# A change to a kernel

A Trainium2 kernel in Tile. Each change is traced through the code before it is run; then its result is given, and at the end why.

## The inputs

From the reference program:

~~~python
D_MODEL = 1024
BATCH = 1
SEQ = 512
DEPTH = 2
N_A = DEPTH // 2
N_B = DEPTH - N_A
POOL_WINDOWS = (2, 4, 8, 16)
N_POOL_GROUPS = len(POOL_WINDOWS)
GROUP_CH = D_MODEL // N_POOL_GROUPS
HEAD_DIM = 64
N_Q_HEADS = D_MODEL // HEAD_DIM
N_KV_HEADS = 4
Q_PER_KV = N_Q_HEADS // N_KV_HEADS
WINDOW = 128
BLOCK = 128
ROPE_THETA = 10000.0
ATTN_SCALE = 1.0 / math.sqrt(HEAD_DIM)
NEG_INF = -1e30
D_FF = 2816
CONV_WIDTH = 3
RMS_EPS = 1e-6
N_MIXERS = 2
N_A_LAYERS = (DEPTH + 1) // 2
N_B_LAYERS = DEPTH // 2
NORM_EPS = 1e-5
D_FF_2 = 4 * D_MODEL
N_MOD = 6
S5_WIDTH = D_MODEL
S5_GROUP = 16
S5_GROUPS = S5_WIDTH // S5_GROUP
S5_STATE = 64
S5_CHUNK = 128
S5_DT_MIN = 0.001
S5_DT_MAX = 0.1
M2_D_INNER = 2 * D_MODEL
M2_HEADDIM = 64
M2_HEADS = M2_D_INNER // M2_HEADDIM
M2_GROUPS = 4
M2_HPG = M2_HEADS // M2_GROUPS
M2_STATE = 128
M2_CONV = 4
M2_CHUNK = 128
M2_CONV_DIM = M2_D_INNER + 2 * M2_GROUPS * M2_STATE
M2_IN_DIM = M2_D_INNER + M2_CONV_DIM + M2_HEADS
M2_DT_MIN = 0.001
def setup_inputs(seed=0):
    out = dict(first_inputs(seed))
    for name, value in second_inputs(seed + 1).items():
        if name != "x":
            out[name + "_2"] = value
    return out
def setup_inputs(seed=0):
    import zlib
    import numpy as np
    out = dict(_drawn_inputs(seed))
    spreads = {}
    factors = {'ffn_conv_b': 3.481,
     'norm_mix_g_2': 5.718,
     'norm_mlp_g_2': 3.869,
     's5_lambda_re_2': 64.0,
     's5_lambda_im_2': 64.0,
     's5_log_dt_2': 64.0,
     's5_b_re_2': 64.0,
     's5_b_im_2': 64.0,
     's5_c_re_2': 64.0,
     's5_c_im_2': 64.0,
     's5_b_glu_2': 8.0,
     'm2_conv_b_2': 43.194,
     'm2_d_2': 52.16,
     'm2_norm_g_2': 25.917}
    for name, (base, spread) in spreads.items():
        noise = np.random.default_rng([zlib.crc32(name.encode()), seed]).standard_normal(out[name].shape)
        drawn = base * np.exp(spread * noise) if base else spread * noise
        out[name] = jnp.asarray(drawn.astype(out[name].dtype))
    for name, factor in factors.items():
        out[name] = (out[name] * factor).astype(out[name].dtype)
    return out
~~~

## The kernel

This version passes the check below. Parts that the changes do not touch are left out, as marked.

~~~python
import math
from contextlib import ExitStack, contextmanager
import numpy as np
import concourse.bass as bass
import concourse.tile as tile
from concourse import mybir
from concourse._compat import with_exitstack
from concourse.masks import make_identity
F32 = mybir.dt.float32
F32R = mybir.dt.float32r
BF16 = mybir.dt.bfloat16
I32 = mybir.dt.int32
# ... lines 13 to 17 left out
P = 128
# ... lines 19 to 50 left out
def net_kernel(ctx: ExitStack, tc: tile.TileContext, I: dict, out: bass.AP, parts=ALL):
    nc = tc.nc
    V, A, G, T = nc.vector, nc.scalar, nc.gpsimd, nc.tensor
    cst = ctx.enter_context(tc.tile_pool(name="cst", bufs=1))
# ... lines 55 to 62 left out
    def nm(s):
        uid[0] += 1
        return f"{s}_{uid[0]}"
    def at(s="a", dt=F32):
        return ap.tile([P, S], dt, tag="a", name=nm(s))
    def tt(s="t", dt=F32):
        return tp.tile([P, S], dt, tag="t", name=nm(s))
# ... lines 70 to 75 left out
    ident = cst.tile([P, P], F32, name="ident")
    make_identity(nc, ident)
# ... lines 78 to 98 left out
    def load_vecs(tiles):
        rows = []
        for t0 in (P * t for t in tiles):
            t1 = min(t0 + P, nrow)
            rt = tt("rt")[:, :P]
            rows.append((t0, t1, rt))
            for name, n in VECS:
                o = voff[name]
                a, b = max(o, t0), min(o + n, t1)
                if a < b:
                    flat = I[name]
# ... lines 110 to 115 left out
        def turn():
            for t0, t1, rt in rows:
                pt = psmm()
                T.transpose(pt[:, :t1 - t0], rt[:t1 - t0, :], ident[:t1 - t0, :t1 - t0])
# ... lines 120 to 130 left out
    def load_x():
        with tc.tile_pool(name="xld", bufs=4) as xld:
            src = I["x"].rearrange("b (t p) d -> (b t) p d", p=P)
            xt = []
            for t in range(4):
                a = xld.tile([P, D], F32, tag="xld", name=nm("xld"))
                nc.sync.dma_start(a, src[t])
                xt.append(a)
            for k in range(KD):
                pt = psmm()
                for t in range(4):
                    T.transpose(pt[:, t * P:(t + 1) * P], xt[t][:, k * P:(k + 1) * P], ident)
                V.tensor_copy(xT[k], pt)
    def wchunk(src, perm=False, gain=None, small=False, later=None):
# ... lines 145 to 154 left out
        if gain is not None:
            for k in range(a):
                g = vc(gain[0], gain[1] + k)
                A.activation(r3(hi)[:, k], r3(st)[:, k], AF.Copy, scale=g)
# ... lines 159 to 164 left out
        def split_():
            A.activation(h_, s_, AF.Copy)
            V.tensor_tensor(l_, s_, f(h_), ALU.subtract)
        split_() if later is None else later.append(split_)
# ... lines 169 to 175 left out
    def mm3(ps, wh, wl, xh, xl, first, last):
        T.matmul(ps, wh, xh, start=first, stop=False)
        T.matmul(ps, wh, xl, start=False, stop=False)
        return T.matmul(ps, wl, xh, start=False, stop=last).ins
# ... lines 180 to 221 left out
    class Norm:
# ... lines 223 to 239 left out
        def rs(self, span, eps):
# ... lines 241 to 243 left out
            for j in range(nb):
                T.matmul(ps[:, j * P:(j + 1) * P], self.acc[:, a + j * P:a + (j + 1) * P], ones, start=True, stop=True)
# ... lines 246 to 248 left out
            dg = tt("dg")
            for j in range(nb):
                V.tensor_scalar(dg[:, j * P:(j + 1) * P], ident, sr[:, j:j + 1], None, ALU.mult)
            out = ps[:, 256:256 + (b - a)]
            for j in range(nb):
                T.matmul(out[:, j * P:(j + 1) * P], ones, dg[:, j * P:(j + 1) * P], start=True, stop=True)
            return out
    def split_to(hi, lo, src, span):
        ts = slice(*span)
        hi_ = A.activation(hi[:, ts], src, AF.Copy)
# ... lines 259 to 326 left out
    class PreScale(PreNorm):
# ... lines 328 to 337 left out
        def parts(self, span):
# ... lines 339 to 341 left out
            return (lambda k: A.activation(hi[k], xT[k][:, ts], AF.Copy, scale=g[k]),
                    lambda k: V.scalar_tensor_tensor(lo[k], xT[k][:, ts], g[k], f(hi[k]), ALU.mult, ALU.subtract))
        def run(self, span):
            if self.rs is None:
                self.rs = xp.tile([P, S], F32, tag="rsx", name=nm("rsx"))
            A.activation(self.rs[:, slice(*span)], self.norm.rs(span, self.eps), AF.Copy)
# ... lines 348 to 377 left out
    def vecmat(pool, W, ncb, col, done, perm=False, queue=nc.gpsimd):
        def total(parts, cb):
            ps = psn.tile([P, 512], F32, tag="n", name=nm("pn"))
            for j in range(3):
                for q in range(4):
                    T.matmul(ps[:, 4 * q + j:4 * q + j + 1], parts[j][:, q * P:(q + 1) * P], one16,
# ... lines 384 to 388 left out
        for cb in range(ncb):
# ... lines 390 to 408 left out
            for j in range(3):
                A.activation(pv[j], av, AF.Copy)
# ... lines 411 to 415 left out
    def ada_units(pool, i):
        if not cond_set:
            cond_set.append(True)
# ... lines 419 to 426 left out
        yield from vecmat(pool, I["ada_w_2"][i], 12, lambda k: cond[:, k:k + 1], done,
                          queue=nc.sync if i else nc.gpsimd)
        if i == 0 and s5_on:
            yield from vecmat(pool, I["s5_w_in_2"][0], 2, lambda k: md(0, 0, k),
                              lambda cb, sums: V.tensor_copy(s5c[:, 4 * cb:4 * cb + 4], sums), perm=True)
    def s5_tables(pool, dr):
# ... lines 433 to 436 left out
        yield from s5_powers(pool, dr, pr, pi, cr, ci, sg, far, near)
        yield
        vr, vi = (at("s5v").rearrange("p (t g) -> p t g", t=8) for _ in range(2))
        for s in range(8):
            A.activation(vr[:, s], pr[:, 7 - s], AF.Copy)
            A.activation(vi[:, s], pi[:, 7 - s], AF.Copy, scale=sg)
        mats = s5_mats(pool, dr, pr, pi, vr, vi, cr, ci, sg)
        next(mats)
        for n in range(8):
            yield from s5_phasors(dr, n, far, near)
# ... lines 447 to 450 left out
    def s5_powers(pool, dr, pr, pi, cr, ci, sg, far, near):
# ... lines 452 to 455 left out
        for src in (I["s5_lambda_re_2"], I["s5_lambda_im_2"]):
# ... lines 457 to 459 left out
            T.transpose(pp[:, :64], t.rearrange("g e p -> g (e p)"), ident[:64, :64])
            o = sm("lamT")
            V.tensor_copy(o, pp[:, :64])
            lam.append(o)
        lr, li = lam
        dt = sm("dt")
        nc.sync.dma_start(dt, I["s5_log_dt_2"].broadcast_to([P, 64]))
# ... lines 467 to 471 left out
        G.memset(sg[:64], -1.0)
        G.memset(sg[64:], 1.0)
# ... lines 474 to 482 left out
        A.activation(cm, th, AF.Sin, scale=0.5)
# ... lines 484 to 486 left out
        V.tensor_tensor(nr, er, cm, ALU.mult)
        V.tensor_tensor(ni, er, sn, ALU.mult)
        G.memset(pr[:, 0], 1.0)
        G.memset(pi[:, 0], 0.0)
        V.tensor_tensor(pr[:, 1], nr, er, ALU.add)
        V.tensor_copy(pi[:, 1], ni)
        V.scalar_tensor_tensor(nr, er, -1.0, nr, ALU.add, ALU.add)
        t1 = sm("t1")
        V.tensor_tensor(sc, lr, lr, ALU.mult)
        V.tensor_tensor(t1, li, li, ALU.mult)
        V.tensor_tensor(sc, sc, t1, ALU.add)
        V.reciprocal(sc, sc)
        V.tensor_tensor(cr, nr, lr, ALU.mult)
        V.tensor_tensor(t1, ni, li, ALU.mult)
        V.tensor_tensor(cr, cr, t1, ALU.add)
        V.tensor_tensor(cr, cr, sc, ALU.mult)
        V.tensor_tensor(ci, ni, lr, ALU.mult)
        V.tensor_tensor(t1, nr, li, ALU.mult)
        V.tensor_tensor(ci, ci, t1, ALU.subtract)
        V.tensor_tensor(ci, ci, sc, ALU.mult)
        V.tensor_scalar(ci, ci, sg, None, ALU.mult)
        def cmul(orr, oi, ar, ai, br, bi, tmp):
            V.tensor_tensor(orr, ar, br, ALU.mult)
            V.tensor_tensor(tmp, ai, bi, ALU.mult)
            V.tensor_tensor(orr, orr, tmp, ALU.subtract)
            V.tensor_tensor(oi, ar, bi, ALU.mult)
            V.tensor_tensor(tmp, ai, br, ALU.mult)
            V.tensor_tensor(oi, oi, tmp, ALU.add)
        yield
        for w in (1, 2, 4):
            o = slice(w + 1, 2 * w + 1)
            top = [a[:, w].unsqueeze(1).broadcast_to([P, w, 64]) for a in (pr, pi)]
            tmp = tt("cm")[:, :64 * w].rearrange("p (t g) -> p t g", t=w)
            cmul(pr[:, o], pi[:, o], pr[:, 1:w + 1], pi[:, 1:w + 1], *top, tmp)
            if w > 1:
                yield
        r8 = dr["r8"]
        V.tensor_scalar(r8, ea, 8.0, None, ALU.mult)
        exp_exact(r8, scr())
        yield
        er_, ei_ = sm("e1r"), sm("e1i")
        V.tensor_scalar(er_, cm, 1.0, None, ALU.add)
        V.tensor_scalar(ei_, sn, sg, None, ALU.mult)
        turn = er_, ei_
        free = iter([(sm("e2r"), sm("e2i")), (lr, li), (dt, th), (er, nr), (ni, sc), (er_, ei_), (cm, sn), (ea, t1)])
        def squared(z):
            o, t = next(free), tt("cm")[:, :64]
            V.tensor_tensor(o[0], z[0], z[0], ALU.mult)
            V.tensor_tensor(t, z[1], z[1], ALU.mult)
            V.tensor_tensor(o[0], o[0], t, ALU.subtract)
            V.scalar_tensor_tensor(o[1], z[0], 2.0, z[1], ALU.mult, ALU.mult)
            return o
        for _ in range(3):
            turn = squared(turn)
        yield
        for tab in (near, far):
            G.memset(tab[0][:, :, 0:1], 1.0)
            G.memset(tab[1][:, :, 0:1], 0.0)
            for w in (1, 2, 4):
                by = [a.unsqueeze(2).broadcast_to([P, 64, w]) for a in turn]
                tmp = tt("cm")[:, :64 * w].rearrange("p (g t) -> p g t", t=w)
                lo, up = slice(0, w), slice(w, 2 * w)
                cmul(tab[0][:, :, up], tab[1][:, :, up], tab[0][:, :, lo], tab[1][:, :, lo], *by, tmp)
                if tab is near or w < 4:
                    turn = squared(turn)
                yield
    def s5_phasors(dr, n, far, near):
        g8 = slice(8 * n, 8 * n + 8)
        wide = lambda t: t.rearrange("p (g a b) -> p g a b", g=8, a=8)
        fr, fi = (t[:, g8].unsqueeze(3).broadcast_to([P, 8, 8, 8]) for t in far)
        nr_, ni_ = (t[:, g8].unsqueeze(2).broadcast_to([P, 8, 8, 8]) for t in near)
        for i, (a, b, c, d, op) in enumerate(((fr, nr_, fi, ni_, ALU.subtract), (fr, ni_, fi, nr_, ALU.add))):
            o, t = tt("ph"), tt("ph")
            V.tensor_tensor(wide(o), a, b, ALU.mult)
            V.tensor_tensor(wide(t), c, d, ALU.mult)
            V.tensor_tensor(o, o, t, op)
            nc.gpsimd.dma_start(dr["tab"][n][:, 512 * i:512 * i + 512], o)
            yield
    def s5_mats(pool, dr, pr, pi, vr, vi, cr, ci, sg):
        zt = tt("s5z")[:, :P]
# ... lines 567 to 575 stand in the diff
        def load(gb):
            g8 = slice(8 * gb, 8 * gb + 8)
            bs = pool.tile([P, 2, 8, 16], F32, tag="bs", bufs=1, name=nm("bs"))
            for e, (u, v) in enumerate(((bre, bim), (bim, bre))):
                nc.gpsimd.dma_start(bs[:64, e], u[g8].rearrange("g p h -> p g h"))
                nc.gpsimd.dma_start(bs[64:, e], v[g8].rearrange("g p h -> p g h"))
            cs = pool.tile([P, 2, 2, 64], F32, tag="cs", bufs=1, name=nm("cs"))
            for e, (u, v) in enumerate(((cre, cim), (cim, cre))):
                nc.gpsimd.dma_start(cs[:, e, 0], u[g8].rearrange("g h p -> (g h) p"))
                nc.gpsimd.dma_start(cs[:, e, 1], v[g8].rearrange("g h p -> (g h) p"))
            return bs, cs
        nxt = load(0)
        yield
        for gb in range(8):
            g8 = slice(8 * gb, 8 * gb + 8)
            bs, cs = nxt
            pc = bgps[0]()
            for e in range(2):
                T.transpose(pc[:, e * P:(e + 1) * P], cs[:, e].rearrange("r a p -> r (a p)"), ident)
            cc = pool.tile([P, 2, 8, 16], F32, tag="cc", bufs=1, name=nm("cc"))
            v8 = lambda o: pc[:, o:o + P].rearrange("p (g h) -> p g h", g=8)
            V.tensor_scalar(cc[:, 0], v8(0), sg, -1.0, ALU.mult, ALU.mult)
            V.tensor_scalar(cc[:, 1], v8(P), -1.0, None, ALU.mult)
            b0 = pool.tile([P, 8, 16], F32, tag="b0", bufs=2, name=nm("b0"))
            b1 = pool.tile([P, 8, 16], F32, tag="b1", bufs=1, name=nm("b1"))
            tb = tt("tb")[:, :P].rearrange("p (g h) -> p g h", g=8)
            crb = cr[:, g8].unsqueeze(2).broadcast_to([P, 8, 16])
            cib = ci[:, g8].unsqueeze(2).broadcast_to([P, 8, 16])
            V.tensor_tensor(b0, bs[:, 0], crb, ALU.mult)
            V.tensor_tensor(tb, bs[:, 1], cib, ALU.mult)
            V.tensor_tensor(b0, b0, tb, ALU.add)
            V.tensor_tensor(b1, bs[:, 1], crb, ALU.mult)
            V.tensor_tensor(tb, bs[:, 0], cib, ALU.mult)
            V.tensor_tensor(b1, b1, tb, ALU.subtract)
            if gb < 7:
                nxt = load(gb + 1)
            yield
            for hf in range(2):
                g4 = slice(8 * gb + 4 * hf, 8 * gb + 4 * hf + 4)
                o4 = slice(4 * hf, 4 * hf + 4)
                wide = lambda t: t.rearrange("p (g t h) -> p g t h", g=4, t=8)
                cp = pool.tile([P, 4, 9, 16], F32, tag="cp", bufs=2, name=nm("cp"))
                tp8 = lambda a: a.unsqueeze(2).broadcast_to([P, 4, 8, 16])
                pw = lambda a: a[:, :, g4].rearrange("p t g -> p g t").unsqueeze(3).broadcast_to([P, 4, 8, 16])
                t = wide(tt("ct"))
                A.activation(cp[:, :, 0], cc[:, 0, o4], AF.Copy)
                V.tensor_tensor(cp[:, :, 1:], tp8(cc[:, 0, o4]), pw(pr[:, 1:]), ALU.mult)
                V.tensor_tensor(t, tp8(cc[:, 1, o4]), pw(pi[:, 1:]), ALU.mult)
                V.tensor_tensor(cp[:, :, 1:], cp[:, :, 1:], t, ALU.add)
                yield
                vp, t = wide(at("vp")), wide(tt("ct"))
# ... lines 627 to 660 stand in the diff
            tz = pool.tile([P, 8, P], F32, tag="tz", bufs=2, name=nm("tz"))
            for s in range(8):
                j = (8 - s) * 16
                nc.gpsimd.dma_start(tz[16 * s:16 * s + 16], dr["kflat"][g8, :, j:j + P].rearrange("g h j -> h g j"))
            yield
            th = pool.tile([P, 8, P], F32, tag="th", bufs=1, name=nm("th"))
            A.activation(th.rearrange("p g (h t) -> p g t h", h=16), tz.rearrange("p g (t h) -> p g t h", t=8), AF.Copy)
            nc.scalar.dma_start(dr["tab"][n][:, 3072:], th.rearrange("p g j -> p (g j)"))
            yield
    class Layer:
        def __init__(self, pre, load, head, body, tail, chain):
            self.pre, self.load, self.head, self.body, self.tail, self.chain = pre, load, head, body, tail, chain
    def seam(before, after):
        nxt = Norm()
        pre = after.pre(nxt)
        for hf in range(2):
            before.tail(hf, nxt)
            with tc.high_priority(offset=1500):
                before.chain(HALVES[hf], nxt, pre)
                if not pre.late:
                    pre.run(HALVES[hf])
        with tc.high_priority(offset=1500):
            if pre.late:
                pre.run(HALVES[0])
                pre.run(HALVES[1])
        after.load()
        after.head(0, pre)
        after.head(1, pre)
    no_bg = lambda n: None
    bg = [no_bg]
    bgps = [psmm]
    def pool_layer(fp):
        ft, sq, dh, dl, ch, xt, xr, band = [], Norm(), [], [], [], [], [], []
        S_ = {}
        ss = fp.tile([P, 8], F32, name="ss")
        rs = fp.tile([P, 4], F32, name="rstm")
        def start():
            A.activation(rs[:, 0:1], eps1, AF.Sqrt)
            src = I["x"].rearrange("b (t p) d -> (b t) p d", p=P)
            for t in range(4):
                a = [at("xld") for _ in range(2)]
                for hf in range(2):
                    nc.sync.dma_start(a[hf], src[t][:, hf * 512:(hf + 1) * 512])
                xt.append(a)
                if t == 1:
                    S_["turn"] = load_vecs((0,))
            line = Line()
            for gi in range(4):
                w = 2 << gi
                B = ht("band", F32)[:, :3 * P].rearrange("p (i t) -> p i t", i=3)
                band.append(B)
                own, nxt, fst = B[:, 0, :], B[:, 1, :], B[:, 2, :]
                keep = lambda a, d, base: line(G.affine_select(
                    a, a, pattern=[[d, P]], compare_op=ALU.is_ge, fill=0.0, base=base, channel_multiplier=-d))
                line(G.memset(B, 1.0 / w))
                keep(own, 1, 0)
                keep(own, -1, w - 1)
                keep(nxt, -1, w - 1 - P)
                for t in range(w - 1):
                    line(G.memset(fst[:, t:t + 1], 1.0 / (t + 1)))
                keep(fst, 1, 0)
                keep(fst, -1, w - 1)
            wv = I["pool_w"][0].rearrange("g (k p) n -> p (g k) n", p=P)
            for n in range(0, KD, 4):
                ch.append(wchunk(wv[:, n:n + 4, :], later=S_.setdefault("split", [])))
        def banded(hf):
            ho = HALVES[hf][0]
            line = S_.setdefault("line", Line())
            def less_token(gi):
                for o in (0, 2):
                    line(V.tensor_tensor(band[gi][:, o], band[gi][:, o], ident, ALU.subtract))
            if hf == 0:
                less_token(0)
            def stats(t):
                for i in range(2):
                    A.activation(tt("xq"), xt[t][i], AF.Square, accum_out=ss[:, 4 * i + t:4 * i + t + 1])
                line(V.tensor_tensor(ss[:, t:t + 1], ss[:, t:t + 1], ss[:, 4 + t:5 + t], ALU.add))
                A.activation(rs[:, t:t + 1], ss[:, t:t + 1], AF.Sqrt, bias=eps1, scale=1.0 / D)
                line(V.reciprocal(rs[:, t:t + 1], rs[:, t:t + 1]))
            for t in (2 * hf, 2 * hf + 1):
# ... lines 741 to 745 left out
                xr.append(a)
# ... lines 747 to 752 left out
            for k in range(KD):
# ... lines 754 to 756 left out
                for j in range(2):
                    t = 2 * hf + j
                    o = ps[:, j * P:(j + 1) * P]
                    T.matmul(o, xr[t][k // 4][:, kq], B[:, 2 if t == 0 else 0, :], start=True, stop=t == 0)
                    if t:
                        T.matmul(o, xr[t - 1][k // 4][:, kq], B[:, 1, :], start=False, stop=True)
                    pe = T.transpose(ps[:, 256 + j * P:256 + (j + 1) * P], xt[t][k // 4][:, kq], ident).ins
                if hf == 0:
                    dh.append(at("dh", F32R))
                    dl.append(at("dl", F32R))
                hi, lo = (t[k][:, ho:ho + 256] for t in (dh, dl))
                last = [A.activation(hi, ps[:, :256], AF.Copy, scale=vc("mix_pre_g", k)).ins,
# ... lines 769 to 775 left out
                else:
                    A.activation(xT[k][:, ho:ho + 256], ps[:, 256:], AF.Copy)
            return last + [pe]
        def tail_(hf, nxt):
# ... lines 780 to 782 left out
            for n in range(0, KD, 2):
                ps = psmm()
                wh, wl = ch[n // 4]
                for q in range(2):
# ... lines 787 to 791 left out
                    if hf == 0:
                        ft.append(tt("f") if n + q < 4 else at("f"))
                    A.activation(ft[n + q][:, a:b], o, AF.Copy, scale=vc("pool_scale", n + q))
# ... lines 795 to 803 left out
    def ffn_layer(l, phases, late=None, rate=3):
        win, wout = I["ffn_w_in"][l], I["ffn_w_out"][l]
# ... lines 806 to 818 left out
        def glu(j, ug, uv):
# ... lines 820 to 826 left out
            S_["ah"].append(hi)
            S_["al"].append(lo)
# ... lines 829 to 838 left out
        def down(n, ps, span, first, last):
            ts = slice(*span)
            ft = S_["ft"]
            if first:
                ft.append(at("f"))
                A.activation(ft[n], ps, AF.Copy)
# ... lines 845 to 887 left out
    def rope_tables():
        fr = tt("fr")[:1, :P]
        for i in range(32):
            G.memset(fr.rearrange("o (r i) -> o r i", r=4)[:, :, i:i + 1], float(ROPE_FREQ[i]))
        sgn = cst.tile([P, 1], F32, name="sgn")
        for r in range(4):
            G.memset(sgn[32 * r:32 * r + 32], 1.0 if r % 2 else -1.0)
        pf = psn.tile([P, 512], F32, tag="n", name="pf")
        T.matmul(pf[:, :P], fr, ones[0:1, :], start=True, stop=True)
# ... lines 897 to 899 left out
        nc.sync.dma_start(posi, I["positions"].broadcast_to([P, S]))
# ... lines 901 to 906 left out
        A.activation(cos, ang, AF.Sin, scale=0.5)
# ... lines 908 to 911 left out
    def attention_layer(cp, pa, C):
        S_ = {"ft": [], "sq": Norm()}
        wo = I["w_o"][0]
        ob = {}
        def load():
            mask = cp.tile([P, 256], F32, name="mask")
            G.memset(mask, 0.0)
            G.affine_select(mask, mask, pattern=[[-1, 256]], compare_op=ALU.is_ge, fill=-1e30, base=P,
                            channel_multiplier=1)
            G.affine_select(mask, mask, pattern=[[1, 256]], compare_op=ALU.is_gt, fill=-1e30, base=0,
                            channel_multiplier=-1)
            s0 = cp.tile([P, 16], F32, name="s0")
            nc.sync.dma_start(s0, I["sinks"].broadcast_to([P, 16]))
            snk, nsk = cp.tile([P, 16], F32, name="snk"), cp.tile([P, 16], F32, name="nsk")
            by = lambda t, pat: t.rearrange(pat, g=4, e=2)
            G.tensor_copy(by(snk, "p (g e j) -> p g e j"), by(s0, "p (g j e) -> p g e j"))
            G.tensor_scalar(nsk, snk, -1.0, None, ALU.mult)
            kz = [at("kz") for g in range(4)]
            C.update(mask=mask, snk=snk, nsk=nsk, kz=kz)
            C["kvw"] = [list(chunks(I["w_kv"], 0, KD, c0, gain=("kv_norm_g", 0))) for c0 in (0, 256)]
        def rope(dst, ps, cs, sn, v):
            qs, t2 = tt("qs"), tt("t2")
            for r in range(4):
                o = 32 * (r ^ 1)
                A.activation(qs[32 * r:32 * r + 32], ps[o:o + 32], AF.Copy)
# ... lines 937 to 939 left out
        def keys_values(hf):
            v = lambda a: a.rearrange("p (j t) -> p j t", j=2)
            half = lambda a: a[:, slice(*HALVES[hf])].unsqueeze(1).broadcast_to([P, 2, 256])
            pk, pv = psmm(), psmm()
            for ps, chs in zip((pk, pv), C["kvw"]):
# ... lines 945 to 948 left out
            rope(kr, pk, half(C["cos"]), half(C["sin"]), v)
            for n in range(2):
                for h in range(2):
                    for e in range(2):
                        A.activation(C["kz"][2 * n + h][64 * e:64 * e + 64, slice(*HALVES[hf])],
                                     kr[64 * h:64 * h + 64, 256 * n:256 * n + 256], AF.Copy, scale=0.125)
# ... lines 955 to 957 left out
        def turn_values(hf):
            vf = C["vf", hf]
            for j in range(2):
                pt = psmm()
                for n in range(2):
                    T.transpose(pt[:, n * P:(n + 1) * P], vf[:, 256 * n + j * P:256 * n + (j + 1) * P], ident)
                v2 = at("v2")[:, :256]
                V.tensor_copy(v2, pt[:, :256])
                C.setdefault("v2", []).append(v2)
        def q_proj(g):
            ps = [psmm(), psmm()]
            chs = list(chunks(I["w_q"][0], 0, KD, g * 256, gain=("mix_pre_g", 8)))
            for q in range(2):
# ... lines 971 to 975 left out
                C.setdefault(("q", g), []).append(qr)
                rope(qr, ps[q], C["cos"], C["sin"], lambda a: a)
        def o_proj(th):
# ... lines 979 to 981 left out
            for n in range(0, KD, 2):
                ps = psmm()
                chs = list(chunks(wo, 0, KD, n * P))
                for q in range(2):
# ... lines 986 to 990 left out
                    if th == 0:
                        ft.append(at("f"))
                    A.activation(ft[n + q][:, slice(*HALVES[th])], o, AF.Copy)
# ... lines 994 to 1000 left out
        def body_():
            st = {}
            def scores(g, n):
# ... lines 1004 to 1006 left out
                for j in range(2):
                    for e in range(2):
                        es_ = slice(64 * e, 64 * e + 64)
                        T.matmul(sc[:, 2 * e + j, k0:], C["q", g][j][es_, n * P:(n + 1) * P],
                                 C["kz"][g][es_, n * P - P + k0:n * P + P], start=True, stop=True)
                s = cp.tile([P, 4, 256], F32, tag="s", bufs=4, name=nm("s"))
                V.tensor_tensor(s[:, :, k0:], sc[:, :, k0:],
                                C["mask"][:, k0:].unsqueeze(1).broadcast_to([P, 4, nk]), ALU.add)
                sm = cp.tile([P, 4, 4], F32, tag="st", bufs=4, name=nm("st"))
# ... lines 1016 to 1025 left out
                G.tensor_tensor(s[:, :, k0:], s[:, :, k0:], rd.unsqueeze(2).broadcast_to([P, 4, nk]), ALU.mult)
                st[g, n] = s
            def turn(g, n):
                s, pts = st[g, n], []
                for hf in range(0 if n else 1, 2):
                    pt = psmm().rearrange("p (r q) -> p r q", r=4)
                    for r in range(4):
                        T.transpose(pt[:, r, :], s[:, r, hf * P:(hf + 1) * P], ident)
                    pT = tt("pT").rearrange("p (r q) -> p r q", r=4)
                    if hf:
                        A.activation(pT, pt, AF.Copy)
                    else:
                        V.tensor_copy(pT, pt)
                    pts.append((hf, pT))
                st[g, n] = pts
            def values(g, n):
# ... lines 1042 to 1047 left out
                for i, (hf, pT) in enumerate(pts):
                    for e in range(2):
                        T.matmul(po[64 * e:64 * e + 64, :256], C["v2"][n - 1 + hf][:, 64 * g:64 * g + 64],
# ... lines 1051 to 1054 left out
                A.activation(hi, pv, AF.Copy)
# ... lines 1056 to 1090 left out
    def mlp_layer(i):
        w1, w2 = I["mlp_w1_2"][i], I["mlp_w2_2"][i]
# ... lines 1093 to 1099 left out
        def squared(r):
            G.tensor_tensor(r, r, r, ALU.mult)
            hi, lo = split(r, at)
            S_["ah"].append(hi)
            S_["al"].append(lo)
# ... lines 1105 to 1135 left out
    def s5_layer(dr, pool, pa):
        S_ = {"gh": [None] * KD, "gl": [None] * KD}
        win, wg = I["s5_w_in_2"][0], I["s5_w_glu_2"][0]
# ... lines 1139 to 1141 left out
        def tabs(n):
            if n < KD:
                vt[n] = [at("vt") for _ in range(2)]
                for i in range(2):
                    nc.gpsimd.dma_start(vt[n][i], dr["tab"][n][:, 1024 + 512 * i:1536 + 512 * i])
                rot[n] = [at("rot") for _ in range(2)]
                for i in range(2):
                    nc.sync.dma_start(rot[n][i], dr["tab"][n][:, 512 * i:512 * i + 512])
        def ctabs(n):
            if n < KD:
                ct[n] = pool.tile([P, 2, 8, P], F32, tag="ct", bufs=2, name=nm("ct"))
                nc.gpsimd.dma_start(ct[n].rearrange("p i g j -> p (i g j)"), dr["tab"][n][:, 2048:])
        def u_out(n, ps, span=FULL):
# ... lines 1155 to 1165 left out
            nc.scalar.dma_start(dr["u"][n].rearrange("s (h g c) -> (h g) s c", h=16, g=8),
                                usc.rearrange("p (s c) -> p s c", s=8))
            U[n] = at("U")
            nc.sync.dma_start(U[n], dr["u"][n].rearrange("s (h j) -> (s h) j", h=16))
        def swapped(src):
            sw = tt("sw")
            A.activation(sw[:64], src[64:], AF.Copy)
            A.activation(sw[64:], src[:64], AF.Copy)
            return sw
        def states(n):
            cs, sn = rot.pop(n)
            dec = tt("dec")
            G.tensor_copy(g3(dec), dr["r8"][:, 8 * n:8 * n + 8].unsqueeze(2).broadcast_to([P, 8, 64]))
            G.memset(g3(dec)[:, :, 0:1], 0.0)
            pv = pa.tile([P, 512], F32, tag="pv", bufs=2, name=nm("pv"))
            for g in range(8):
                w = min(P, 512 - g * 64)
                S_["states"] = T.matmul(pv[:, g * 64:g * 64 + w], vt[n][g // 4][:, (g % 4) * P:(g % 4) * P + P],
# ... lines 1184 to 1195 left out
            G.memset(g3(x_)[:, :, 0:1], 0.0)
            V.tensor_tensor(g3(x_)[:, :, 1:], g3(st)[:, :, :63], g3(sw)[:, :, :63], ALU.add)
            xs[n] = x_
        def outputs(n):
            py = pa.tile([P, 512], F32, tag="py", bufs=1, name=nm("py"))
            for g in range(8):
                w = min(P, 512 - g * 64)
                o = py[:, g * 64:g * 64 + w]
                T.matmul(o, ct[n][:, 1, g], U[n][:, g * 64:g * 64 + w], start=True, stop=False)
                S_["last"] = T.matmul(o, ct[n][:, 0, g], xs[n][:, g * 64:g * 64 + w], start=False, stop=True).ins
            ct.pop(n), U.pop(n), xs.pop(n)
            ys = tt("ys")
            A.activation(ys, py, AF.Copy)
            nc.scalar.dma_start(dr["y"][n].rearrange("g (j c) -> j g c", c=64), g3(ys))
        def gelu(n):
            yf = tt("yf")
            nc.sync.dma_start(yf, dr["y"][n].rearrange("g (h j) -> (g h) j", h=16))
# ... lines 1213 to 1216 left out
            A.activation(c3(hi), nat, AF.Copy)
            G.tensor_tensor(c3(lo), nat, f(c3(hi)), ALU.subtract)
# ... lines 1219 to 1315 left out
    def ssd_layer(pool, dpool, pa):
        win, wout = I["m2_w_in_2"][0], I["m2_w_out_2"][0]
# ... lines 1318 to 1322 left out
        C = {}
# ... lines 1324 to 1327 left out
        def load():
            tri = pool.tile([P, P], F32, name="tri")
            G.memset(tri, 0.25)
            G.affine_select(tri, tri, pattern=[[1, P]], compare_op=ALU.is_ge, fill=0.0, base=0,
# ... lines 1332 to 1334 left out
            for c in range(4):
                nc.sync.dma_start(dtb[32 * c:32 * c + 32], I["m2_dt_bias_2"].rearrange("o h -> h o"))
                nc.sync.dma_start(alog[32 * c:32 * c + 32], I["m2_a_log_2"].rearrange("o h -> h o"))
            dv = pool.tile([P, 32], F32, name="dv")
            nc.sync.dma_start(dv, I["m2_d_2"].broadcast_to([P, 32]))
# ... lines 1340 to 1346 left out
        def steps_dt(pd):
            v, e = sm("v"), sm("e")
            for c in range(4):
                A.activation(v[32 * c:32 * c + 32], pd[96:, c * P:(c + 1) * P], AF.Copy)
# ... lines 1351 to 1377 left out
            for i, a in enumerate((dt, acs, e)):
                T.transpose(pt[:, i * P:(i + 1) * P], a, ident)
# ... lines 1380 to 1393 left out
        def bc_evac(g, pb_, pc_):
# ... lines 1395 to 1398 left out
            for c in range(4):
                T.transpose(pt[:, c * P:(c + 1) * P], bf[:, c * P:(c + 1) * P], ident)
            A.activation(bt, pt, AF.Copy, scale=0.5)
            Y[g] = dict(bf=bf, cf=cf, bt=bt)
        def proj_bc(g):
            hh, hl = S_["pre"].hi, S_["pre"].lo
            ps = []
            for c0 in (bc0 + g * P, cc0 + g * P):
                ps.append(psmm())
# ... lines 1408 to 1411 left out
        def proj_x(g):
            hh, hl = S_["pre"].hi, S_["pre"].lo
            xs = Y[g]["xs"] = [at("xs") for _ in range(4)]
            for n in (0, 2):
# ... lines 1416 to 1420 left out
                for q in range(2):
# ... lines 1422 to 1424 left out
                    for c in range(4):
                        T.transpose(pt[:, c * P:(c + 1) * P], t[:, c * P:(c + 1) * P], ident)
                    for c in range(4):
                        d = xs[c][:, (n + q) * P:(n + q + 1) * P]
                        if c % 2:
                            A.activation(d, pt[:, c * P:(c + 1) * P], AF.Copy, scale=0.5)
                        else:
                            V.tensor_scalar(d, pt[:, c * P:(c + 1) * P], 0.5, None, ALU.mult)
        def proj_z(g):
            hh, hl = S_["pre"].hi, S_["pre"].lo
            pz = [psmm() for _ in range(4)]
            for wh, wl, k0, n in chunks(win, 0, KD, g * 512, ncol=512, kmax=2):
                for t in range(4):
                    ts = slice(t * P, (t + 1) * P)
                    for k in range(n):
                        kk = k0 + k
                        T.matmul(pz[t], hh[kk][:, ts], wh[:, k], start=kk == 0, stop=False)
                        T.matmul(pz[t], hh[kk][:, ts], wl[:, k], start=False, stop=False)
                        T.matmul(pz[t], hl[kk][:, ts], wh[:, k], start=False, stop=kk == KD - 1)
# ... lines 1444 to 1446 left out
            for t in range(4):
# ... lines 1448 to 1450 left out
                gate.append(gt)
# ... lines 1452 to 1466 left out
        def bcast(a, o, d=64):
            return a[:, o:o + 8].unsqueeze(2).broadcast_to([P, 8, d])
        def st1(i):
# ... lines 1470 to 1475 left out
            nc.gpsimd.dma_start(ab.rearrange("p r l -> p (r l)"),
                                C["acd"][o:o + 8].rearrange("r l -> (r l)").unsqueeze(0).broadcast_to([P, 8 * P]))
# ... lines 1478 to 1480 left out
            T.matmul(pc[:, :P], y["bf"][:, cs], y["cf"][:, cs], start=True, stop=True)
# ... lines 1482 to 1486 left out
            G.tensor_tensor(ab, ab, cbm.unsqueeze(1).broadcast_to([P, 8, P]), ALU.mult)
            xd = tt("xd")
            G.tensor_tensor(h8(xd), h8(y["xs"][c]), bcast(tm[:, 0], o), ALU.mult)
            xe = None
            if c < 3:
                xe = tt("xe")
                G.tensor_tensor(h8(xe), h8(y["xs"][c]), bcast(tm[:, 2], o), ALU.mult)
            y[c] = [ab, decb, xd, xe]
        def st2(i):
# ... lines 1496 to 1501 left out
            for r in range(8):
                w = min(P, 512 - 64 * r)
                ins = T.matmul(pdg[:, 64 * r:64 * r + w], ab[:, r], xd[:, 64 * r:64 * r + w], start=True, stop=True)
# ... lines 1505 to 1507 left out
            if c:
                po = pb()
                T.matmul(po, y["cf"][:, cs], state, start=True, stop=True)
                V.tensor_tensor(h8(yy), h8(po), bcast(C["eac"], o), ALU.mult)
                V.tensor_tensor(yy, yy, pdg, ALU.add)
            else:
                A.activation(yy, pdg, AF.Copy)
            if c < 3:
                pst = pb()
                T.matmul(pst, y["bt"][:, cs], xe, start=True, stop=True)
                ns = tt("st")
                if state is None:
                    A.activation(ns, pst, AF.Copy)
                else:
                    G.tensor_tensor(h8(ns), h8(state), decb.unsqueeze(2).broadcast_to([P, 8, 64]), ALU.mult)
# ... lines 1523 to 1525 left out
            G.tensor_tensor(h8(sk), h8(y["xs"][c]), bcast(C["dv"], 8 * g), ALU.mult)
# ... lines 1527 to 1538 left out
        def st3(i):
# ... lines 1540 to 1542 left out
            if c == 0:
                gb = C["gb"] = pool.tile([P, 512], F32, tag="gb", bufs=1, name=nm("gb"))
                nc.gpsimd.dma_start(gb, I["m2_norm_g_2"][:, g * 512:(g + 1) * 512].broadcast_to([P, 512]))
# ... lines 1546 to 1552 left out
            V.scalar_tensor_tensor(yy, yy, rr, C["gb"], ALU.mult, ALU.mult)
        def st4(i):
# ... lines 1555 to 1564 left out
            for j in range(4):
                line(T.transpose(pt[:, j * P:(j + 1) * P], yy[:, j * P:(j + 1) * P], ident))
            for j in range(4):
                js = slice(j * P, (j + 1) * P)
                A.activation(y["yh"][j][:, cs], pt[:, js], AF.Copy)
                V.tensor_tensor(y["yl"][j][:, cs], pt[:, js], f(y["yh"][j][:, cs]), ALU.subtract)
        def head(hf, pre):
            S_["pre"] = pre
            raw = S_.setdefault("raw", {})
            def evac(i, q, ps, span):
                if hf == 0:
                    raw[i] = tt("raw")
                A.activation(raw[i][:, slice(*span)], ps, AF.Copy)
# ... lines 1578 to 1623 left out
    def finish(last, span, fin, gf):
        dst = out.rearrange("b (t p) d -> (b t) p d", p=P)
        for t in range(span[0] // P, span[1] // P):
# ... lines 1627 to 1629 left out
            for hf in range(2):
                pt = psmm()
                pts.append(pt)
                for k in range(4):
                    T.transpose(pt[:, k * P:(k + 1) * P], xT[4 * hf + k][:, t * P:(t + 1) * P], ident)
# ... lines 1635 to 1650 left out
    dr = {"r8": cst.tile([P, 64], F32, name="r8")}
    dpl = ctx.enter_context(tc.tile_pool(name="dpl", bufs=1, space=DRAM))
    dr["tab"] = dpl.tile([8, P, 4096], F32, name="d_tab")
    dr["u"] = dpl.tile([8, 8, 8192], F32, name="d_u")
    dr["y"] = dpl.tile([8, 8, 8192], F32, name="d_y")
    dr["kflat"] = dpl.tile([64, 16, 256], F32, name="d_k")
    dr["k"] = dr["kflat"].rearrange("g h (z j) -> g h z j", z=2)
# ... lines 1658 to 1674 left out
    def opened(key, **kw):
        stack = ExitStack()
        p_ = stack.enter_context(tc.tile_pool(name=key, bufs=1, reuse_waits="tile", **kw))
        open_pools.append((key, stack))
# ... lines 1679 to 1682 left out
    def start_ada(i):
        work.gens.append(ada_units(opened("adp"), i))
    def start_tables():
# ... lines 1686 to 1688 left out
        work.gens.append(s5_tables(keep, dr))
# ... lines 1690 to 1697 left out
    for name in names:
# ... lines 1699 to 1720 left out
        elif name == "ffn1":
# ... lines 1722 to 1729 left out
            if toeplitz_due:
                work.gens.append(s5_toeplitz(opened("stz"), dr))
# ... lines 1732 to 1735 left out
        else:
# ... lines 1737 to 1740 left out
            if toeplitz_due:
                work.gens.append(s5_toeplitz(opened("stz"), dr))
# ... lines 1743 to 1747 left out
            if name == "s5":
                layer = s5_layer(dr, opened("s5p"), opened("s5ps", space=PSUM))
# ... lines 1750 to 1763 left out
    if last:
        gf = fin.tile([P, D], F32, name="gf")
        nc.sync.dma_start(gf, I["final_norm_g_2"].unsqueeze(0).broadcast_to([P, D]))
    nxt = None if names[-1] in ("mlp0", "mlp1", "s5", "ssd") else Norm()
    for hf in range(2):
# ... lines 1769 to 1772 left out
_INS = [
# ... lines 1774 to 1776 left out
    "s5_lambda_im_2", "s5_log_dt_2", "s5_b_re_2", "s5_b_im_2", "s5_c_re_2", "s5_c_im_2", "s5_d_2",
# ... lines 1778 to 1794 left out
~~~

## The check

Each version is built for the chip and then run in the instruction-level simulator with its race detector on. The run must end, and the outputs must be finite and agree with the reference within bounds. A version can fail by a data race, a semaphore race, a deadlock, NaN or inf, wrong values, a read of memory that it has not written, or a refusal by the build. The simulator fills memory that was never written with NaN and refuses most reads of bytes that still belong to an earlier tile. Tile gives a tile its slot at its first write; tiles of one tag take their slots in the order in which the code first writes them, while other ready work may be reordered; a deadlock over slots is found when the kernel is built. The race detector takes semaphore waits and drains, with what follows from them, as order. Queue order serves between TensorE's matmuls and transposes, except in the row-tile case below; on another engine it does not order a compute instruction's write after an earlier compute instruction's read, whatever the distance. It also counts as data races, when nothing orders them, two engines on one PSUM bank and 32-partition quadrant, reads included; two matmuls from different row tiles of one tiling mode into one bank and quadrant; and two Pool instructions in which different Q7 cores both read or both write the same 16 partitions, the cores being counted from each operand's start partition. A wait on an engine's compute instruction covers its earlier compute instructions. Most reads of SBUF or PSUM bytes last written under another tensor's name are refused, padding included.

## Change 1, to the kernel above

~~~diff
--- before.py
+++ after.py
@@ -567,9 +567,16 @@
         V.memset(zt, 0.0)
         for gb in range(8):
             nc.gpsimd.dma_start(dr["k"][8 * gb:8 * gb + 8, :, 0].rearrange("g h j -> (g h) j"), zt)
-        dg = pool.tile([16, 64], F32, name="s5dg")
+        dg = pool.tile([P, 16], F32, name="s5dg")
+        eye = pool.tile([P, 16], F32, name="s5eye")
+        G.memset(dg, 0.0)
+        V.tensor_tensor(eye, ident[:, 0:16], ident[:, 32:48], ALU.add)
+        for i in (64, 96):
+            V.tensor_tensor(eye, eye, ident[:, i:i + 16], ALU.add)
         with nc.allow_non_contiguous_dma("4 KB"):
-            nc.sync.dma_start(dg, I["s5_d_2"][0].rearrange("(g h) -> h g", h=16))
+            for i in range(4):
+                nc.sync.dma_start(dg[32 * i:32 * i + 16],
+                                  I["s5_d_2"][0].rearrange("(n g h) -> g h n", g=4, h=16)[i])
         pend = []
         bre, bim = I["s5_b_re_2"][0], I["s5_b_im_2"][0]
         cre, cim = I["s5_c_re_2"][0], I["s5_c_im_2"][0]
@@ -627,34 +634,33 @@
                 V.tensor_tensor(vp, tp8(b0[:, o4]), pw(vr), ALU.mult)
                 V.tensor_tensor(t, tp8(b1[:, o4]), pw(vi), ALU.mult)
                 V.tensor_tensor(vp, vp, t, ALU.add)
-                pend.append((gb, hf, cp, vp, b0, dg))
+                pend.append((gb, hf, cp, vp, b0, dg, eye))
                 yield
                 if len(pend) > 1:
                     s5_store(pool, dr, *pend.pop(0))
         while pend:
             s5_store(pool, dr, *pend.pop(0))
             yield
-    def s5_store(pool, dr, gb, hf, cp, vp, b0, dg):
+    def s5_store(pool, dr, gb, hf, cp, vp, b0, dg, eye):
         g4 = slice(8 * gb + 4 * hf, 8 * gb + 4 * hf + 4)
         o4 = slice(4 * hf, 4 * hf + 4)
         c4, vt = tt("c4").rearrange("p (g h t) -> p g h t", g=4, h=16), tt("vt")
-        kt = tt("kt")[:16].rearrange("p (g j) -> p g j", g=4)
+        kt = tt("kt")[:, :P]
         tab4 = lambda i: dr["tab"][gb][:, (i + 1) * 1024:(i + 2) * 1024].rearrange("p (g j) -> p g j", g=8)[:, o4]
         A.activation(c4.rearrange("p g h t -> p g t h"), cp[:, :, 1:, :], AF.Copy)
         nc.scalar.dma_start(tab4(1), c4.rearrange("p g h t -> p g (h t)"))
         pv, pk = bgps[0](), bgps[0]()
         for g in range(4):
             T.transpose(pv[:, g * P:(g + 1) * P], vp[:, g].rearrange("p s h -> p (s h)"), ident)
-            T.matmul(pk[:16, g * P:(g + 1) * P], b0[:, 4 * hf + g, :],
+        for g in range(4):
+            T.matmul(pk[32 * g:32 * g + 16, :P], b0[:, 4 * hf + g, :],
                      cp[:, g, :8, :].rearrange("p t h -> p (t h)"), start=True, stop=True)
         A.activation(vt, pv, AF.Copy)
         nc.scalar.dma_start(tab4(0), vt.rearrange("p (g j) -> p g j", g=4))
-        A.activation(kt, pk[:16].rearrange("p (g j) -> p g j", g=4), AF.Copy)
-        dd = pool.tile([16, 4, 16], F32, tag="dd", bufs=1, name=nm("dd"))
-        G.tensor_tensor(dd, ident[:16, :16].unsqueeze(1).broadcast_to([16, 4, 16]),
-                        dg[:, g4].unsqueeze(2).broadcast_to([16, 4, 16]), ALU.mult)
-        V.tensor_tensor(kt[:, :, :16], kt[:, :, :16], dd, ALU.add)
-        nc.scalar.dma_start(dr["k"][g4, :, 1].rearrange("g h j -> h g j"), kt)
+        A.activation(kt, pk[:, :P], AF.Copy)
+        V.scalar_tensor_tensor(kt[:, :16], eye, dg[:, 2 * gb + hf:2 * gb + hf + 1], kt[:, :16], ALU.mult, ALU.add)
+        for g in range(4):
+            nc.scalar.dma_start(dr["k"][8 * gb + 4 * hf + g, :, 1], kt[32 * g:32 * g + 16])
     def s5_toeplitz(pool, dr):
         for n in range(8):
             g8 = slice(8 * n, 8 * n + 8)
~~~

### Trace

1. The hunks, in order.
 - `s5_mats` setup: `dg` goes from `[16, 64]` to `[P, 16]`. A new tile `eye` `[P, 16]` appears in the same pool. There is one Pool memset of `dg`, three VectorE adds into `eye`, and four sync DMAs into `dg[32*i:32*i+16]`.
 - `pend.append(...)` and the signature of `s5_store`: `eye` is passed through.
 - `kt`: from 16 partitions by four groups of 128 columns to 128 partitions by 128 columns, tag `t`.
 - The `pk` matmuls: from `pk[:16, g*P:(g+1)*P]` to `pk[32*g:32*g+16, :P]`, in a loop of their own after the transposes.
 - Evacuation: `A.activation(kt, pk[:, :P], AF.Copy)`.
 - Diagonal: the `dd` tile and its two instructions become one `V.scalar_tensor_tensor`.
 - Store: one DMA becomes four, each of 16 partitions.

2. Is the layout of `dg` right? `s5_d_2[0]` has 1024 elements. With `(n g h) -> g h n`, g=4 and h=16 give n=16, and `[i]` is a `[16, 16]` view in (h, n). The destination `dg[32*i:32*i+16]` is `[16, 16]`, so the shapes agree. Element (32i+h, n) holds D of group 4n+i, channel h. The consumer takes column `2*gb+hf`, hence group 8gb+4hf+i. At gb=0, hf=0 that is groups 0 to 3; at gb=3, hf=1, column 7 gives 28 to 31; at gb=7, hf=1, column 15 gives 60 to 63. All 64 groups are covered and the index is right.

3. Are all bytes of `dg` written? `G.memset(dg, 0.0)` covers 128 partitions by 16 columns, and the four DMAs overwrite rows 0-15, 32-47, 64-79 and 96-111. The overlap of memset and DMA is one that Tile tracks on the tile and orders by semaphore. The gap rows stay zero and are legal to read.

4. Is `eye` right? `ident[:, 0:16]` has ones at (h, h), `ident[:, 32:48]` at (32+h, h), and the loop adds `64:80` and `96:112`. The sum is one at (32i+h, h) for i in 0..3 and zero elsewhere. All 128 rows are written by the first add before the in-place adds. The inputs start at partition 0, so no quadrant mismatch arises. Both tiles are small, and `dg` itself shrinks from 256 to 64 bytes per partition, so no space sum is called for.

5. Matmul operands. `b0[:, 4*hf+g, :]` is `[128, 16]`, so K=128 and M=16; the moving operand is `[128, 128]`. The output has 16 partitions by 128 columns, at start partitions 0, 32, 64 and 96. The Trainium skill's TensorE page allows outputs at those starts, where the start selects the column tile. The outputs fit in one bank: 128 fp32 is 512 bytes.

6. Do the four matmuls collide in the bank? All use the full 128 rows, so there are no different row tiles. They lie in four different column tiles, and TensorE queue order serves. Each has `start=True`, whose clearing of bits reaches only its own quadrant, as the skill's PSUM page gives the zero region. Nothing accumulates later, so no partial sum is lost.

7. Which bytes of `pk` are written? By g:
 - g=0: partitions 0-15, columns 0-127.
 - g=1: partitions 32-47.
 - g=2: partitions 64-79.
 - g=3: partitions 96-111.
 M=16 gives 16 output rows, not 32. The skill's PSUM page says that on the inactive partitions of a written quadrant the bit is set and the data stays untouched. So partitions 16-31, 48-63, 80-95 and 112-127 of columns 0-127 receive no data from this code. There is no memset of `pk` either: `pv, pk = bgps[0](), bgps[0]()` only takes the tiles, and the next users of `pk` are these matmuls.

8. Which bytes of `pk` are read? `A.activation(kt, pk[:, :P], AF.Copy)` reads all 128 partitions by 128 columns, 64 partitions of which step 7 leaves unwritten. Before the change the read was `pk[:16]` and the four matmuls filled exactly those 16 partitions over 512 columns. Now half of the read lies outside every write. If the bank has not been used there, it holds the NaN fill. If an earlier tile of the slot wrote it, the bytes still belong to that tile. The latter is refused outright by the stated check, and the former is a read of memory never written. The body of `bgps[0]`'s allocator may be left out, but `psmm()` is used throughout as a plain PSUM tile that its matmul fills, and nothing printed fills it first.

9. Does the gap matter downstream? `V.scalar_tensor_tensor(kt[:, :16], eye, dg[...], kt[:, :16], ...)` carries whatever came in on the gap rows. The DMAs take only `kt[32*g:32*g+16]`, so the stored values would be right. That does not save the version, for the refusal falls at the activation's read and not at an output.

10. The diagonal instruction itself: `eye` and `kt` are SBUF inputs both from partition 0, and the scalar is `[P, 1]` fp32 from SBUF. It computes eye·D + kt, which is the former `dd` plus `kt`. It is legal.

11. The stores: `dr["k"][8*gb+4*hf+g, :, 1]` is `[16, 128]` for h and j, and the source is `[16, 128]`. The first trip writes groups 0-3, the last 60-63. These are the z=1 halves; `zt` fills the z=0 halves, which are disjoint. Later Toeplitz loads depend on these writes through the DRAM tile's tracking.

12. Slots of tag `t`: `c4`, `vt`, `kt` are still first written in the order of their allocation, so no slot deadlock arises from the move. Removing `dd` takes no handwritten wait away.

13. Weighing: indices, layout, tiling and arithmetic hold. The one fault is the full-height read of `pk` after half-height writes. It occurs on every schedule, at the first `s5_store` (gb=0, hf=0). The forecast is that the simulator refuses that read as stale or unwritten PSUM. A NaN report is the lesser alternative label for the same place, and a build refusal is unlikely.

Verdict before the run: it reads memory that it has not written, or goes out of bounds (chance of passing: 4 in 100).

### Result

The version read memory that it had not written, or went out of bounds.

~~~text
RuntimeError: Attempt to read data for psum tensor pb_400_2187 (id: 62) accessed memory that's potentially conflicting with
  - pb_206_1100 (line 1694, id: 39)
~~~

## Trying a fix

Step 8 already found this fault. `pb_400_2187` (id 62) is likely a `pk` from `bgps[0]()`; `pb_206_1100` (id 39, line 1694) is likely the earlier tile still owning the gap rows. Data for those rows, before the activation, is what a repair must supply.

~~~diff
--- before.py
+++ after.py
@@ -653,4 +653,5 @@
         for g in range(4):
             T.transpose(pv[:, g * P:(g + 1) * P], vp[:, g].rearrange("p s h -> p (s h)"), ident)
+        V.memset(pk[:, :P], 0.0)
         for g in range(4):
             T.matmul(pk[32 * g:32 * g + 16, :P], b0[:, 4 * hf + g, :],
~~~

The memset writes all 128 partitions by 128 columns, exactly what the activation reads. Each matmul has `start=True`, so it overwrites its 16 rows whatever the bits say. Tile orders the memset before the overlapping matmuls, and standing after the transposes it keeps `pv` written before `pk`. No space is added. The remaining risk is a second fault in the layout or stores, never yet reached; steps 2 to 4 and 11 argue against one. Chance of passing: 86 in 100.

The patched version passed the check.

The pass confirms that `pk` was the tile refused, a link that the try only called likely, and that the new layout gives right values; it was not run on a chip. The memset only quiets the check, since no stored row depends on the rows that it alone fills; the matmuls now wait for VectorE.

"is what a repair must supply" is too strong: evacuating and updating each 16-row slice would avoid reading the gaps.

## Why change 1 failed

The deciding rule is the check's: most reads of bytes last written under another tensor's name are refused, padding included. Writing part of a tile does not make its other rows readable. The earlier kernel was protected because it wrote and read exactly `pk[:16]`.

On a chip (not run) only the checker objects: activation and `scalar_tensor_tensor` work per partition, and the DMAs take only `kt[32 * g:32 * g + 16]`, so stale rows are never stored.

The trace in hindsight. The cause was reached properly; steps 7 and 8 decided it, and the pass of the patched version bears them out. Step 8 left open NaN fill or another tile's bytes; the message settles the latter. Step 13 placed the failure at the first `s5_store`. Steps 7 and 8 rested in part on the unprinted allocator of `bgps[0]`; the pass removes that doubt.

The recount agrees: 1024 / (4 × 16) = 16 columns of `dg`, and column `2*gb+hf` runs 0 to 15. Step 9's view that the stored values would be right fits the code and the pass, since filling the gap rows changes no stored row. The trace named no second fault, and the patched version showed none.

To carry over. Where writes fill only part of a tile, as 16-row matmul outputs at the starts of 32-partition quadrants do, compare the bytes written with those that each read covers; gaps count as unwritten even if nothing later uses them.
